# A change to a kernel

A Trainium2 kernel in raw Bass. Each change is traced through the code before it is run; then its result is given, and at the end why.

## The inputs

From the reference program:

~~~python
D_MODEL = 1024
BATCH = 1
SEQ = 512
DEPTH = 1
CHUNK = 64
LEFT_CHUNKS = 8
BAND = (LEFT_CHUNKS + 1) * CHUNK
N_HEADS = 8
HEAD_DIM = 64
D_ATTN = N_HEADS * HEAD_DIM
D_CONV = 512
CONV_K = 31
MAX_REL = 128
D_FF = 2816
FFN_CONV_K = 3
EPS = 1e-6
NEG_INF = -1e30
IN_WIDTHS = (D_ATTN, D_ATTN, D_ATTN, D_CONV, D_CONV, D_MODEL, D_MODEL)
D_IN = D_ATTN * 3 + D_CONV * 2 + D_MODEL * 2
N_MEM = 256
R_HEAD = 64
R_HEADS = D_MODEL // R_HEAD
R_WIDTH = R_HEADS * R_HEAD
R_LORA_W = 64
R_LORA_A = 64
R_LORA_G = 160
LNX_EPS = 64e-5
N_HEADS_2 = 16
N_KV = 4
N_HG = N_HEADS_2 // N_KV
CMP_BLOCK = 32
CMP_STRIDE = 16
CMP_HIDDEN = 256
SEL_BLOCK = 64
SEL_TOPK = 16
WINDOW = 512
Q_BLOCK = 32
FORCE_SCORE = 1e4
REL_BUCKETS = 32
REL_MAX_DIST = 128
CA_HEADS = 4
CA_HEAD_DIM = D_MODEL // CA_HEADS
CONV_W = 3
NORM_EPS = 1e-6
QK_EPS = 1e-6
RWKV_COLS = 3 * R_WIDTH + R_LORA_W + R_LORA_A + R_LORA_G
NSA_KV = N_KV * HEAD_DIM
NSA_COLS = N_HEADS_2 * HEAD_DIM + 6 * NSA_KV + 3 * N_HEADS_2
def setup_inputs(seed=0):
    out = dict(first_inputs(seed))
    for name, value in second_inputs(seed + 1).items():
        if name != "x":
            out[name + "_2"] = value
    return out
def setup_inputs(seed=0):
    import zlib
    import numpy as np
    out = dict(_drawn_inputs(seed))
    spreads = {}
    factors = {'b_ada': 2.892,
     'b_in': 7.749,
     'b_dw_conv': 7.42,
     'b_conv_ln': 8.0,
     'b_conv_o': 8.0,
     'b_dw_ffn': 8.0,
     'rel_bias_2': 64.0,
     'norm_mix_2': 4.876,
     'rwkv_w2_2': 23.049,
     'rwkv_a0_2': 4.537,
     'rwkv_kk_2': 64.0,
     'rwkv_ka_2': 8.0,
     'rwkv_lnx_w_2': 64.0,
     'rwkv_lnx_b_2': 64.0,
     'nsa_q_gain_2': 64.0,
     'nsa_k_gain_2': 64.0,
     'cmp_pe_k_2': 64.0,
     'cmp_pe_v_2': 29.672,
     'norm_cross_2': 33.752,
     'norm_mem_2': 39.551,
     'ca_q_gain_2': 38.569,
     'ca_k_gain_2': 43.718,
     'norm_ffn_2': 33.664,
     'ffn_conv_b_2': 47.088,
     'cmp_w1_k_2': 3.88,
     'cmp_w2_k_2': 3.86,
     'cmp_w1_v_2': 3.45,
     'cmp_w2_v_2': 2.901}
    for name, (base, spread) in spreads.items():
        noise = np.random.default_rng([zlib.crc32(name.encode()), seed]).standard_normal(out[name].shape)
        drawn = base * np.exp(spread * noise) if base else spread * noise
        out[name] = __import__('jax').numpy.asarray(drawn.astype(out[name].dtype))
    for name, factor in factors.items():
        out[name] = (out[name] * factor).astype(out[name].dtype)
    return out
~~~

## The kernel

This version passes the check below. Parts that the changes do not touch are left out, as marked.

~~~python
from collections import namedtuple
from contextlib import ExitStack
import numpy as np
import concourse.bass as bass
from concourse import mybir
ALU = mybir.AluOpType
ACT = mybir.ActivationFunctionType
F32 = mybir.dt.float32
F32R = mybir.dt.float32r
AX_X = mybir.AxisListType.X
P = 128
S = 512
D = 1024
DT = D // P
DH = 64
D_FF = 2816
FT = D_FF // P
NEG = -1e30
EPS = 1e-6
CHUNK = 64
H1 = 8
CONV_K = 31
# ... lines 23 to 25 left out
H2, N_KV = 16, 4
HG = H2 // N_KV
BUCKETS = 32
CMP_BLOCK, CMP_STRIDE = 32, 16
# ... lines 30 to 32 left out
N_MEM = 256
LINE = 640
W_SLOTS = 4
# ... lines 36 to 42 left out
ADA_FIRST, ADA_LATE = 16, 32
U0 = {}
N_RING = 0
for _name, _n in STREAM:
    U0[_name] = N_RING
# ... lines 48 to 66 left out
C0 = {}
N_COLS = 0
for _name, _n in COLUMNS:
    C0[_name] = N_COLS
# ... lines 71 to 78 left out
def norm_steps(n):
    return dict(pe=n, act=n + 1, dve=n + 2)
def turn_steps(n):
    return dict(pe=n, act=n)
FFN1 = dict(ev=2 * FT, conv=FT, tap=2 * FT, gelu=FT, dve=2 * FT, prod=FT)
FFN2 = dict(ev=2 * FT, conv=FT, tap=FT, gelu=FT, dve=FT, prod=FT)
NORM_SPLIT = dict(pe=DT, act=2 * DT + 1, dve=2 * DT + 2)
# ... lines 86 to 93 stand in the diff
    ("norm_r", norm_steps(DT)), ("rlora", dict(ev=3, act=3)), ("rprep", dict()), ("rchunks", dict()),
    ("nsa", dict(ev=20)),
    ("cmp_k", dict()), ("cmp", dict(pe=6, act=6)), ("nturn", turn_steps(4)), ("cmp_p", dict()), ("attend2", dict(pair=H2 // 2 * 4 * 2)),
# ... lines 97 to 103 stand in the diff
_values = {name: 0 for name in COUNTERS}
N_ENDS = 0
for _name, _steps in STAGES:
    BASE[_name] = Base(N_ENDS, **_values)
    N_ENDS += _name not in RUN_ON
    for _k, _v in _steps.items():
        _values[_k] += _v
def build_program(nc, stream, cols, const, onehot, c_rows, x_t, mem_t, line1, table2, w2a2, g2, cmp_w2, out, scratch, rows):
    with ExitStack() as ctx:
        def sb(name, shape):
            return ctx.enter_context(nc.sbuf_tensor(name, shape, F32))
        def sem(name):
            return ctx.enter_context(nc.semaphore(name))
        X = sb("X", [P, DT, S])
        h_at = nc.sbuf_base
        H = sb("H", [P, DT, S])
        W = sb("W", [P, W_SLOTS, D])
        PRM = sb("PRM", [P, N_COLS])
        ZERO = sb("ZERO", [P, 8])
        CON = sb("CON", [P, N_CONST])
        SQ = sb("SQ", [P, 4, S])
        ST = sb("ST", [P, 2, S])
        MOD = sb("MOD", [P, 48])
        GM = sb("GM", [P, 5 * DT])
        OMU = sb("OMU", [P, 28])
        DEC = sb("DEC", [P, DT, S // CHUNK])
        GT = sb("GT", [P, S // P, 3 * H2])
        CW2 = sb("CW2", [P, 2, P + DH])
        TAB = sb("TAB", [BUCKETS, H2])
        SM = sb("SM", [P, 64])
        SEL = sb("SEL", [P, P])
        big_at = nc.sbuf_base
        BIG = sb("BIG", [P, 68, S])
        HR = nc.alloc_sbuf_tensor_at("HR", [P, DT, S], F32R, offset=h_at)
        psum = [ctx.enter_context(nc.psum_tensor(f"bank{b}", [P, S], F32)) for b in range(8)]
        def prm(name, j=0, n=1):
            return PRM[:, C0[name] + j:C0[name] + j + n]
        def con(name, n=None, lo=0, hi=P):
            width = dict(CONSTS)[name]
            return CON[lo:hi, K0[name]:K0[name] + (n or width)]
        s_prm = sem("params_loaded")
        s_x = sem("x_loaded")
        w_full = [sem(f"w_full{j}") for j in range(W_SLOTS)]
        unit_done = sem("unit_done")
        s_ev = sem("banks_read")
        s_act = sem("act_step")
        s_dve = sem("dve_step")
        s_pe = sem("pe_step")
        s_bar = sem("stage_end")
        p_sc = sem("pair_scores_ready")
        p_max = sem("pair_max_ready")
# ... lines 155 to 160 left out
        p_out = [sem(f"pair_output_copied{c}") for c in range(2)]
# ... lines 162 to 168 left out
        s_glu = sem("gate_ready")
# ... lines 170 to 178 left out
        s_hlow = sem("mixer_input_low_ready")
        s_mem = sem("mem_loaded")
# ... lines 181 to 187 stand in the diff
        s_rows = sem("bias_rows_stored")
        s_small = sem("small_weights_loaded")
        s_lora = sem("lora_loaded")
        s_bias2 = sem("bias2_loaded")
        s_line2 = sem("bias2_line")
# ... lines 193 to 211 left out
        s_sel = sem("selector_steps")
# ... lines 213 to 238 left out
        x_rec = sem("query_reciprocal_ready")
        x_q = sem("query_normed")
# ... lines 241 to 248 stand in the diff
        z_rec = sem("cross_reciprocals_ready")
        z_nrm = sem("cross_probs_scaled")
# ... lines 251 to 268 left out
                self.inc(ins)
                eng.wait_ge(self.s, self.n)
# ... lines 271 to 283 stand in the diff
        def pe_project(pe, stage, rhs, n_units, width=S):
            base = BASE[stage]
            e0 = base.ev
            with pe.Fori(0, n_units // 4) as i:
                for j in range(4):
                    pe_unit(pe, stage, 0, j, i, 4, rhs, psum[j][:, 0:width], 4 * i + (e0 + j - 3))\
                        .then_inc(unit_done, 1)
        def act_project(act, stage, dst, n_units, bias=None, func=ACT.Identity, width=S):
# ... lines 292 to 299 left out
        def split_weights(pool, stage, first=0, last=None, freed=None):
            n = dict(STREAM)[stage]
            u0, p0 = U0[stage], 2 * SPLIT0[stage]
            def one(j, i=None, per=1):
                u = u0 + j
                slot, half = u % W_SLOTS, u % S_SLOTS
                at = 0 if i is None else per * i
                pool.wait_ge(w_full[slot], 16 * (u // W_SLOTS + 1) + (0 if i is None else 16 * (per // W_SLOTS) * i))
                pool.wait_ge(unit_done, at + (u - S_SLOTS + 1) if freed is None else freed)
                nc.gpsimd.tensor_tensor(WH[:, half, :], W[:, slot, :], ZERO[:, 0:1].to_broadcast([P, D]), ALU.add)\
                    .then_inc(s_split, 1)
                pool.wait_ge(s_split, 2 * at + (p0 + 2 * j + 1))
                nc.gpsimd.tensor_tensor(WL[stage][half], W[:, slot, :], WH[:, half, :], ALU.subtract)\
                    .then_inc(s_split, 1)
            if last is not None:
                for j in range(first, last):
                    one(j)
                return
            with pool.Fori(0, n // W_SLOTS) as i:
                for j in range(W_SLOTS):
                    one(j, i, W_SLOTS)
            for j in range(n // W_SLOTS * W_SLOTS, n):
                one(j)
# ... lines 323 to 328 left out
        def pe_unit_split(pe, stage, j, i, per, hi, lo, bank, ev_wait, first=0, ready=None):
# ... lines 330 to 343 left out
        def act_norm_hi(act, stage, hi, shift=None):
# ... lines 345 to 349 left out
        def dve_norm_lo(dve, stage, hi, lo, shift=None):
# ... lines 351 to 359 left out
        def act_hi(act, hi, src):
            for k, dst in enumerate(hi):
                nc.scalar.activation(dst, src[k], ACT.Copy).then_inc(s_act, 1)
        def dve_lo(dve, first, hi, src, lo):
            for k, dst in enumerate(lo):
                dve.wait_ge(s_act, first + k + 1)
                nc.vector.tensor_tensor(dst, src[k], hi[k], ALU.subtract).then_inc(s_dve, 1)
        def pe_norm(pe, stage, n, width=S):
            base = BASE[stage]
            for k in range(n):
                pe.wait_ge(s_act, base.act + k + 1)
                nc.tensor.matmul(psum[7][:, 0:width], con("ones"), SQ[:, k % 4, 0:width],
                                 start=(k == 0), stop=(k == n - 1)).then_inc(s_pe, 1)
        def act_norm(act, stage, src, n, width=S):
            base = BASE[stage]
            for k in range(n):
                if k >= 4:
                    act.wait_ge(s_pe, base.pe + k - 3)
                nc.scalar.activation(SQ[:, k % 4, 0:width], src[:, k, 0:width], ACT.Square).then_inc(s_act, 1)
            act.wait_ge(s_dve, base.dve + 1)
            nc.scalar.activation(ST[:, 1, 0:width], ST[:, 0, 0:width], ACT.Sqrt).then_inc(s_act, 1)
        def dve_rstd(dve, stage, n, width=S):
# ... lines 382 to 388 left out
        def dve_norm(dve, stage, src, dst, gain, n, shift=None, width=S):
            base = BASE[stage]
            dve_rstd(dve, stage, n, width)
            for k in range(n):
                nc.vector.scalar_tensor_tensor(dst[:, k, 0:width], src[:, k, 0:width], gain[:, k:k + 1],
                                               ST[:, 0, 0:width], ALU.mult, ALU.mult).then_inc(s_dve, 1)
            if shift is not None:
                for k in range(n):
                    dve.wait_ge(s_dve, base.dve + 2 + k + 1)
                    nc.vector.tensor_scalar_add(dst[:, k, 0:width], dst[:, k, 0:width], shift[:, k:k + 1])
# ... lines 399 to 407 left out
        def pe_turn(pe, stage, blocks):
            base = BASE[stage]
            for b, four in enumerate(blocks):
                if b >= 4:
                    pe.wait_ge(s_act, base.act + b - 3)
                for q, src in enumerate(four):
                    last = nc.tensor.transpose(psum[b % 4][:, q * P:(q + 1) * P], src, con("ident"))
                last.then_inc(s_pe, 1)
        def act_turn(act, stage, dsts):
            base = BASE[stage]
            for b, dst in enumerate(dsts):
                act.wait_ge(s_pe, base.pe + b + 1)
                n = dst.shape[-1] if len(dst.shape) == 2 else dst.shape[-1] * dst.shape[-2]
                src = psum[b % 4][:, 0:n]
                if len(dst.shape) == 3:
# ... lines 423 to 429 stand in the diff
                    u = units[i]
                    for c in range(2):
                        if i >= 2:
# ... lines 433 to 438 stand in the diff
                        pe.wait_ge(p_nrm, 2 * (a0 + j) + c + 1)
                        if j >= 1:
                            pe.wait_ge(p_pt[c], a0 + j)
                        for b in range(units[j]["nk"] // P):
                            last = nc.tensor.transpose(psum[4 + c][:, b * P:(b + 1) * P],
                                                       PB[stage][j % 4][c][:, b * P:(b + 1) * P], con("ident"))
                        last.then_inc(p_tr, 1)
                if i >= SUM:
                    j = i - SUM
                    u = units[j]
                    bank = psum[6 + u["pair"] % 2]
                    if u["first"]:
                        if u["pair"] >= 2:
                            for done in p_out:
                                pe.wait_ge(done, BASE_OUT[stage] + u["pair"] - 1)
                        if blocks is not None:
                            for c in range(2):
                                v, p = blocks(u["pair"], c)
                                nc.tensor.matmul(bank[DH * c:DH * (c + 1), :], v, p, start=True, stop=False)
                    for copied in p_pt:
                        pe.wait_ge(copied, a0 + j + 1)
                    for b in range(u["nk"] // P):
                        for c in range(2):
                            last = nc.tensor.matmul(bank[DH * c:DH * (c + 1), u["cols"]], u["v"][c][b],
                                                    PT[stage][j % 2][c][:, b * P:(b + 1) * P],
# ... lines 464 to 470 stand in the diff
                    j = i - TURN
                    w = units[j]["nk"]
                    act.wait_ge(p_tr, 2 * (a0 + j) + 1)
                    if j >= 2:
                        act.wait_ge(p_pv, a0 + j - 1)
                    nc.scalar.activation(PT[stage][j % 2][0][:, 0:w], psum[4][:, 0:w], ACT.Copy).then_inc(p_pt[0], 1)
                if i < n:
                    w = units[i]["nk"]
                    for c in range(2):
                        m = 2 * (i % 4) + c
                        act.wait_ge(p_max, 2 * (a0 + i) + c + 1)
# ... lines 482 to 487 stand in the diff
        def dve_pairs(dve, stage, units, out):
            a0, n = BASE[stage].pair, len(units)
            def scores(i, c):
                u = units[i]
# ... lines 492 to 495 left out
                nc.vector.tensor_tensor_reduce(PB[stage][i % 4][c][:, 0:w], psum[2 * (i % 2) + c][:, 0:w], u["bias"][c],
                                               -1.0, 3.0e38, ALU.add, ALU.min, SM[:, m:m + 1]).then_inc(p_max, 1)
            for i in range(n + SUM + 2):
                if i < n:
                    scores(i, 0)
                if 1 <= i < n + 1:
                    m = 2 * ((i - 1) % 4)
                    dve.wait_ge(p_exp, 2 * (a0 + i))
                    nc.vector.reciprocal(SM[:, 16 + m:18 + m], SM[:, 8 + m:10 + m]).then_inc(p_rec, 1)
                if i < n:
                    scores(i, 1)
                if TURN <= i < n + TURN:
                    j = i - TURN
                    w = units[j]["nk"]
# ... lines 510 to 512 left out
                    nc.vector.tensor_copy(PT[stage][j % 2][1][:, 0:w], psum[5][:, 0:w]).then_inc(p_pt[1], 1)
# ... lines 514 to 520 stand in the diff
                for c in range(2):
                    m = 16 + 2 * (i % 4) + c
                    p = PB[stage][i % 4][c][:, 0:u["nk"]]
                    if u["gate"] is None:
                        ins = nc.gpsimd.tensor_scalar(p, p, SM[:, m:m + 1], None, ALU.mult)
# ... lines 526 to 531 stand in the diff
            dve.wait_ge(p_out[0], pair + 1)
            nc.vector.tensor_tensor(OT1P[1][pair], psum[6 + pair % 2][:, :], OT1P[0][pair], ALU.subtract)\
                .then_inc(p_out[1], 1)
        def half_out2(pair, c):
            h = 2 * HG * (pair // HG) + HG * c + pair % HG
            lo = DH * (h % 2)
            return OT2[h // 2][lo:lo + DH, :], psum[6 + pair % 2][DH * c:DH * (c + 1), :]
        def act_out2(act, pair):
            nc.scalar.activation(*half_out2(pair, 0), ACT.Copy).then_inc(p_out[0], 1)
        def dve_out2(dve, pair):
            nc.vector.tensor_copy(*half_out2(pair, 1)).then_inc(p_out[1], 1)
        def pe_blocks(pe):
            for qi in range(S // P):
                for c in range(2):
                    for p in range(2):
                        for hg in range(HG):
                            lo = DH * c
                            at = (qi * 8 + HG * p + hg) % 16 * 32
# ... lines 550 to 558 left out
                        last = nc.tensor.transpose(psum[4 + 2 * c + p][:, qi * P:(qi + 1) * P], src, con("ident"))
# ... lines 560 to 568 left out
        def dve_blocks(dve):
# ... lines 570 to 607 left out
            for c in range(2):
                dve.wait_ge(b_dve, 27 + c)
                for p in range(2):
# ... lines 611 to 613 left out
                    last = V.tensor_tensor(f, rec, GT[:, :, 3 * h:3 * (h + HG):3], ALU.mult)
# ... lines 615 to 618 left out
        def pe_mix(pe, stage, per, gates, pair_a, pair_b):
            base = BASE[stage]
            e0 = base.ev
            def made(first):
                return lambda k: pe.wait_ge(s_dve, base.dve + first + k + 1)
            for n in range(DT):
                bk = [psum[4 * (n % 2) + q][:, :] for q in range(4)]
# ... lines 626 to 631 stand in the diff
                else:
                    pe_unit_split(pe, stage, u + 1, 0, 0, *pair_a, bk[1], None, ready=None if n else made(0))\
# ... lines 634 to 637 left out
        def late_loads(act, n):
            if n:
                act.wait_ge(s_late, 4 * n)
            for j in range(4):
                act.dma_start(AW[:, j, :], stream[ADA_FIRST + 4 * n + j]).then_inc(late_full[j], 16)
        def late_modulation(dve, n):
            for j in range(4):
                dve.wait_ge(late_full[j], 16 * (n + 1))
                at = ADA_FIRST + 4 * n + j
                nc.vector.scalar_tensor_tensor(AW[:, j, :], AW[:, j, :], 1.0, CB, ALU.mult, ALU.mult,
                                               accum_out=MOD[:, at:at + 1]).then_inc(s_late, 1)
        def act_mix(act, stage, per, bias_a, bias_b, y, hi):
# ... lines 650 to 657 left out
            for n in range(DT):
                act.wait_ge(s_ev, e0 + n - 1)
                for h, bias in enumerate((bias_a, bias_b)):
                    act.wait_ge(unit_done, u0 + per * n + 2 * h + 1)
                    b = 0.0 if bias is None else PRM[:, C0["b_in"] + bias + n:C0["b_in"] + bias + n + 1]
                    nc.scalar.activation(SQ[:, 2 * (n % 2) + h, :], psum[4 * (n % 2) + 2 * h][:, :], ACT.Sigmoid,
                                         bias=b).then_inc(s_glu, 1)
# ... lines 665 to 783 left out
        h_tiles = [H[:, k, :] for k in range(DT)]
        h_lo = [HR[:, k, :] for k in range(DT)]
# ... lines 786 to 796 left out
        for name, at, stages in (("WL_A", 60, ("mix1", "mixo1", "up1", "down1", "up2", "down2")),
                                 ("WL_N", 36, ("nsa",))):
# ... lines 799 to 802 left out
        H1P = rtiles(46, 8, "H1_HI"), h_lo
# ... lines 804 to 812 left out
        Q1, K1, V1 = BIG[:, 0:4, :], BIG[:, 4:8, :], BIG[:, 8:12, :]
        VT1 = BIG[:, 12:16, :]
        LEAD = 32
        GPAD = LEAD + S
        GLU = BIG[:, 16:21, :].rearrange("p a b -> p (a b)")[:, 0:4 * GPAD].rearrange("p (a b) -> p a b", b=GPAD)
        CV = BIG[:, 21:25, :]
        CVP = rtiles(16, 4, "CV_HI"), rtiles(21, 4, "CV_LO")
# ... lines 820 to 863 left out
        CB = BIG[:, 58:60, :].rearrange("p a b -> p (a b)")
        AW = BIG[:, 33:41, :].rearrange("p a b -> p (a b)").rearrange("p (s d) -> p s d", s=4)
        MP = [BIG[:, 2 + 2 * k:4 + 2 * k, :].rearrange("p a b -> p (a b)") for k in range(2)]
        units1 = []
# ... lines 868 to 1127 left out
            nc.tensor.matmul(psum[7][:, :], con("ones", lo=DH, hi=DH + 1), RROW, start=True, stop=True).then_inc(n_rstd, 1)
# ... lines 1129 to 1264 left out
                nc.tensor.matmul(psum[bank][:, 0:width], con("ones"), SQ[:, n % 4, 0:width], start=first, stop=last)\
# ... lines 1266 to 1542 left out
        def _(pool):
            pool.memset(ZERO[:, :], 0.0).then_inc(s_pool, 1)
            pool.wait_ge(s_pool, 1)
            pool.memset(ZERO[:, 1:2], EPS).then_inc(s_pool, 1)
            pool.memset(ZERO[:, 2:3], LNX_EPS).then_inc(s_pool, 1)
            pool.dma_start(CB, c_rows[:, :]).then_inc(s_c, 16)
            pool.dma_start(X[:], x_t.rearrange("(k p) t -> p k t", p=P)).then_inc(s_x, 16)
# ... lines 1550 to 1552 left out
            line = BIG[0:H1, 42:44, :].rearrange("p a b -> p (a b)")
            pool.dma_start(line[:, 383:383 + 257], line1[:, :]).then_inc(s_line, 16)
            pool.wait_ge(s_line, 16)
            pool.tensor_copy(line[:, 0:383], line[:, 383:384].to_broadcast([H1, 383])).then_inc(s_pool, 1)
# ... lines 1557 to 1562 stand in the diff
            pool.dma_start(BIAS1[:, :, :], rows[0:H1].rearrange("h p m -> p h m")).then_inc(s_bias, 16)
            pool.wait_ge(s_bias, 16)
            pool.memset(BIAS1[0:CHUNK, :, S - CHUNK:S], NEG).then_inc(s_pool, 1)
# ... lines 1566 to 1576 stand in the diff
            split_weights(pool, "down1")
            pool.wait_ge(s_bar, 3 * (BASE["norm_r"].index))
            pool.dma_start(LR[:, 0, :], w2a2[:, :]).then_inc(s_lora, 16)
            pool.wait_ge(s_bar, 3 * (BASE["rchunks"].index))
            pool.dma_start(LR[:, 1, :], g2[:, 0, :]).then_inc(s_lora, 16)
            pool.dma_start(LR[0:32, 2, :], g2[0:32, 1, :]).then_inc(s_lora, 16)
            pool.wait_ge(s_bar, 3 * (BASE["nsa"].index))
            split_weights(pool, "nsa")
            pool.wait_ge(s_bar, 3 * (BASE["nsa"].index + 1))
            pool.dma_start(BIAS2[:, :, :], rows[H1:H1 + H2].rearrange("h p m -> p h m")).then_inc(s_bias2, 16)
            pool_pairs(pool, "attend2", units2)
            pool.wait_ge(s_bar, 3 * (BASE["attend2"].index + 1))
# ... lines 1589 to 1597 left out
        def _(pe):
            pe.wait_ge(s_small, 48)
            nc.tensor.matmul(psum[1][0:H2, :], TAB[:, :], BIG[0:BUCKETS, 41, :], start=True, stop=True)\
                .then_inc(s_hot, 1)
# ... lines 1602 to 1627 stand in the diff
            pe_project_split(pe, "mixo1", *Y1P, DT)
            stage_end(pe, "mixo1")
            pe_norm(pe, "post_mix", DT)
# ... lines 1631 to 1704 left out
        def _(act):
# ... lines 1706 to 1752 stand in the diff
            stage_end(act, "mixo1")
            act_norm(act, "post_mix", Z1, DT)
            stage_end(act, "post_mix")
            act_norm(act, "norm_ffn1", X, DT)
# ... lines 1757 to 1784 left out
            for g in range(N_KV):
                lo = DH * (g % 2)
# ... lines 1787 to 1818 left out
        def _(dve):
            V = nc.vector
# ... lines 1821 to 1827 stand in the diff
            V.memset(BIG[DH:DH + 1, 64, 16:P:32], 1.0).then_inc(s_sel, 1)
# ... lines 1829 to 1897 stand in the diff
            dve.wait_ge(s_mod, 1)
            V.tensor_tensor(GM[:, 16:24], MOD[:, 16:24], prm("g_post_mix", 0, 8), ALU.mult)
            V.scalar_tensor_tensor(GM[:, 24:32], MOD[:, 32:40], 1.0, prm("g_pre_ffn", 0, 8), ALU.add, ALU.mult)
            V.tensor_tensor(GM[:, 32:40], MOD[:, 40:48], prm("g_post_ffn", 0, 8), ALU.mult)
# ... lines 1902 to 1929 left out
            for g in range(N_KV):
                lo = DH * (g % 2)
# ... lines 1932 to 2040 left out
        "b_ada": col(one["b_ada"]), "b_in": col(one["b_in"]), "w_dw_conv": taps(one["w_dw_conv"]),
# ... lines 2042 to 2071 left out
~~~

## The check

Each version is built for the chip and then run in the instruction-level simulator with its race detector on. The run must end, and the outputs must be finite and agree with the reference within bounds. A version can fail by a data race, a semaphore race, a deadlock, NaN or inf, wrong values, a read of memory that it has not written, or a refusal by the build. The simulator fills memory that was never written with NaN and refuses most reads of bytes that still belong to an earlier tile. The race detector takes semaphore waits and drains, with what follows from them, as order. Queue order serves between TensorE's matmuls and transposes, except in the row-tile case below; on another engine it does not order a compute instruction's write after an earlier compute instruction's read, whatever the distance. It also counts as data races, when nothing orders them, two engines on one PSUM bank and 32-partition quadrant, reads included; two matmuls from different row tiles of one tiling mode into one bank and quadrant; and two Pool instructions in which different Q7 cores both read or both write the same 16 partitions, the cores being counted from each operand's start partition. A wait on an engine's compute instruction covers its earlier compute instructions. Most reads of SBUF or PSUM bytes last written under another tensor's name are refused, padding included.

## Change 1, to the kernel above

~~~diff
--- before.py
+++ after.py
@@ -86,8 +86,7 @@
 MIX = dict(ev=DT, glu=2 * DT, dve=3 * DT, act=DT)
 MIX2 = dict(ev=DT, glu=2 * DT, dve=5 * DT, act=3 * DT)
 STAGES = [
-    ("ada", dict(act=1, dve=1, ev=4)), ("norm_x", norm_steps(DT)), ("glu", dict(ev=8, glu=4)),
-    ("qkv", dict(ev=12, act=DT)), ("turn_v", turn_steps(4)), ("ln", dict(pe=2, act=13, dve=15)),
+    ("ada", dict(act=1, dve=1, ev=4)), ("glu", dict(ev=8, glu=4)), ("qkv", dict(ev=12, act=DT)),
     ("attend1", dict(pair=H1 // 2 * 4)), ("mix1", MIX), ("mixo1", dict(ev=8)),
     ("post_mix", norm_steps(DT)), ("norm_ffn1", NORM_SPLIT), ("up1", FFN1), ("down1", dict()),
     ("post_ffn1", norm_steps(DT)),
@@ -97,7 +96,7 @@
     ("mix2", MIX2), ("cross", dict(ev=24)), ("cao", dict(ev=8)), ("norm_f", NORM_SPLIT), ("up2", FFN2),
     ("down2", dict()),
 ]
-RUN_ON = ("ada", "mix2", "cross")
+RUN_ON = ("ada", "glu", "qkv", "attend1", "mix2", "cross")
 COUNTERS = ("act", "dve", "pe", "ev", "pair", "glu", "tap", "conv", "gelu", "prod")
 Base = namedtuple("Base", ("index",) + COUNTERS)
 BASE = {}
@@ -181,7 +180,26 @@
         s_c = sem("c_loaded")
         s_hot = sem("bias2_products")
         s_chain = sem("vector_chain")
-        s_cv = sem("taps_done")
+        s_cv = [sem(f"taps_done{j}") for j in range(4)]
+        f_pad = sem("conv_padding_ready")
+        f_sq = sem("first_squares_ready")
+        f_sum = sem("first_squares_summed")
+        f_root = sem("first_root_ready")
+        f_rec = sem("first_reciprocal_ready")
+        f_hat = sem("first_norm_ready")
+        f_h = sem("first_input_ready")
+        l_sum = sem("conv_sums_ready")
+        l_mean = sem("conv_mean_ready")
+        l_cent = sem("conv_centred")
+        l_sq = sem("conv_squared")
+        l_root = sem("conv_deviation_ready")
+        l_rec = sem("conv_reciprocal_ready")
+        l_norm = sem("conv_normed")
+        l_act = sem("conv_activated")
+        l_hi = sem("conv_high_ready")
+        l_lo = sem("conv_low_ready")
+        v_tr = sem("values_turned")
+        v_c = sem("turned_values_copied")
         s_blk = sem("blocks_ready")
         s_tap0 = sem("line_ready")
         s_pool = sem("pool_step")
@@ -241,8 +259,8 @@
         x_kroot = sem("key_root_ready")
         x_krec = sem("key_reciprocal_ready")
         x_k = sem("key_normed")
-        x_vt = sem("values_turned")
-        x_vc = sem("turned_values_copied")
+        x_vt = sem("cross_values_turned")
+        x_vc = sem("cross_turned_values_copied")
         z_sc = sem("cross_scores_ready")
         z_max = sem("cross_max_ready")
         z_exp = sem("cross_probs_ready")
@@ -271,13 +289,15 @@
         def stage_end(eng, stage):
             eng.drain().then_inc(s_bar, 1)
             eng.wait_ge(s_bar, 3 * (BASE[stage].index + 1))
-        def pe_unit(pe, stage, n, j, i, per, rhs, bank, ev_wait, lo=0):
+        def pe_unit(pe, stage, n, j, i, per, rhs, bank, ev_wait, lo=0, ready=None):
             u = U0[stage] + j
             slot = u % W_SLOTS
             pe.wait_ge(w_full[slot], 16 * (u // W_SLOTS + 1) + (per // W_SLOTS) * 16 * i)
             if ev_wait is not None:
                 pe.wait_ge(s_ev, ev_wait)
             for k, r in enumerate(rhs):
+                if ready is not None:
+                    ready(k)
                 last = nc.tensor.matmul(bank, W[:, slot, (lo + k) * P:(lo + k + 1) * P], r,
                                         start=(k == 0), stop=(k == len(rhs) - 1))
             return last
@@ -423,7 +443,7 @@
                     src = src.rearrange("p (a b) -> p a b", b=dst.shape[-1])
                 nc.scalar.activation(dst, src, ACT.Copy).then_inc(s_act, 1)
         TURN, SUM = 3, 4
-        def pe_pairs(pe, stage, units, blocks=None):
+        def pe_pairs(pe, stage, units, blocks=None, first=None):
             a0, n = BASE[stage].pair, len(units)
             for i in range(n + SUM):
                 if i < n:
@@ -433,6 +453,8 @@
                             pe.wait_ge(p_max, 2 * (a0 + i - 2) + c + 1)
                         nc.tensor.matmul(psum[2 * (i % 2) + c][:, 0:u["nk"]], u["q"][c], u["k"][c], start=True,
                                          stop=True).then_inc(p_sc, 1)
+                if i == 1 and first is not None:
+                    first(pe)
                 if TURN <= i < n + TURN:
                     j = i - TURN
                     for c in range(2):
@@ -464,7 +486,7 @@
                                                     start=(blocks is None and b == 0),
                                                     stop=(b == u["nk"] // P - 1 and (blocks is None or u["last"])))
                     last.then_inc(p_pv, 1)
-        def act_pairs(act, stage, units, out):
+        def act_pairs(act, stage, units, out, first=None):
             a0, n = BASE[stage].pair, len(units)
             for i in range(n + SUM + 2):
                 if TURN <= i < n + TURN:
@@ -482,6 +504,8 @@
                         nc.scalar.activation(PB[stage][i % 4][c][:, 0:w], PB[stage][i % 4][c][:, 0:w], ACT.Exp,
                                              scale=-1.0, bias=SM[:, m:m + 1], accum_out=SM[:, 8 + m:9 + m])\
                             .then_inc(p_exp, 1)
+                if i == 1 and first is not None:
+                    first(act)
                 if i >= SUM + 2 and units[i - SUM - 2]["last"]:
                     act.wait_ge(p_pv, a0 + i - SUM - 1)
                     out(act, units[i - SUM - 2]["pair"])
@@ -514,7 +538,7 @@
                 if i >= SUM + 2 and units[i - SUM - 2]["last"]:
                     dve.wait_ge(p_pv, a0 + i - SUM - 1)
                     out(dve, units[i - SUM - 2]["pair"])
-        def pool_pairs(pool, stage, units):
+        def pool_pairs(pool, stage, units, between=None):
             a0 = BASE[stage].pair
             for i, u in enumerate(units):
                 pool.wait_ge(p_rec, a0 + i + 1)
@@ -526,6 +550,162 @@
                     else:
                         ins = nc.gpsimd.tensor_scalar(p, p, SM[:, m:m + 1], u["gate"][c], ALU.mult, ALU.mult)
                     ins.then_inc(p_nrm, 1)
+                if between is not None:
+                    between(i)
+        def pe_values1(pe):
+            pe.wait_ge(l_mean, 1)
+            pe.wait_ge(l_root, 1)
+            for t in range(4):
+                for j in range(4):
+                    last = nc.tensor.transpose(psum[4 + t][:, j * P:(j + 1) * P], V1[:, j, t * P:(t + 1) * P], con("ident"))
+                last.then_inc(v_tr, 1)
+            pe.wait_ge(v_c, 4)
+        def act_values1(act):
+            for t in range(4):
+                act.wait_ge(v_tr, t + 1)
+                nc.scalar.activation(VT1[:, t, :], psum[4 + t][:, :], ACT.Copy).then_inc(v_c, 1)
+        def pe_front(pe):
+            for k in range(DT):
+                pe.wait_ge(f_sq, k + 1)
+                nc.tensor.matmul(psum[7][:, :], con("ones"), SQ[:, k % 4, :], start=(k == 0), stop=(k == DT - 1))\
+                    .then_inc(f_sum, 1)
+            base = BASE["glu"]
+            for u in range(8):
+                if u == 1:
+                    pe.wait_ge(s_tap0, 1)
+                if u == 2:
+                    pe.wait_ge(s_sel, 5)
+                pe_unit(pe, "glu", 0, u, 0, 0, h_tiles, psum[u % 4][:, :], base.ev + u - 3 if u >= 4 else None,
+                        ready=None if u else lambda k: pe.wait_ge(f_h, k + 1)).then_inc(unit_done, 1)
+            base = BASE["qkv"]
+            for u in range(12):
+                pe_unit(pe, "qkv", 0, u, 0, 0, h_tiles, psum[u % 4][:, :], base.ev + u - 3).then_inc(unit_done, 1)
+                if u == 6:
+                    for k in range(4):
+                        pe.wait_ge(s_cv[k], CONV_K)
+                        last = nc.tensor.matmul(psum[6][:, :], con("ones"), CV[:, k, :], start=(k == 0), stop=(k == 3))
+                    last.then_inc(l_sum, 1)
+                if u == 8:
+                    pe.wait_ge(f_root, 1)
+                    for k in range(4):
+                        pe.wait_ge(l_sq, k + 1)
+                        last = nc.tensor.matmul(psum[7][:, :], con("ones"), SQ[:, k, :], start=(k == 0), stop=(k == 3))
+                    last.then_inc(l_sum, 1)
+            pe.wait_ge(s_ev, base.ev + 12)
+            pe.wait_ge(s_pool, 5)
+        def act_front(act):
+            base = BASE["glu"]
+            act.wait_ge(s_x, 16)
+            for k in range(DT):
+                if k >= 4:
+                    act.wait_ge(f_sum, k - 3)
+                nc.scalar.activation(SQ[:, k % 4, :], X[:, k, :], ACT.Square).then_inc(f_sq, 1)
+            act.wait_ge(f_sum, DT)
+            act.wait_ge(s_pool, 3)
+            nc.scalar.activation(ST[:, 1, :], psum[7][:, :], ACT.Sqrt, scale=1.0 / D, bias=ZERO[:, 1:2]).then_inc(f_root, 1)
+            act.wait_ge(s_sel, 4)
+            nc.scalar.activation(SEL[:, :], psum[2][:, 0:P], ACT.Copy).then_inc(s_sel, 1)
+            act.wait_ge(s_ev, 4)
+            for k in range(DT):
+                act.wait_ge(f_hat, k + 1)
+                nc.scalar.activation(H[:, k, :], H[:, k, :], ACT.Identity, scale=GM[:, 8 + k:9 + k], bias=MOD[:, k:k + 1])\
+                    .then_inc(f_h, 1)
+            line2 = BIG[0:H2, 44:46, :].rearrange("p a b -> p (a b)")
+            act.wait_ge(s_tap0, 2)
+            act.dma_start(scratch[1, 0:H2, :], line2[:, 0:LINE]).then_inc(s_line2, 16)
+            for g in range(4):
+                act.wait_ge(unit_done, U0["glu"] + 2 * g + 2)
+                if g >= 2:
+                    act.wait_ge(s_ev, base.ev + 2 * (g - 1))
+                nc.scalar.activation(SQ[:, 2 + g % 2, :], psum[2 * (g % 2) + 1][:, :], ACT.Sigmoid, bias=prm("b_in", 16 + g))\
+                    .then_inc(s_glu, 1)
+            act.wait_ge(s_line2, 16)
+            act.wait_ge(f_h, DT)
+            act_hi(act, H1P[0], h_tiles)
+            act.wait_ge(s_ev, BASE["qkv"].ev)
+            for j in range(12):
+                act.wait_ge(unit_done, U0["qkv"] + j + 1)
+                nc.scalar.activation(BIG[:, j, :], psum[j % 4][:, :], ACT.Identity, scale=DH ** -0.5 if j < 4 else 1.0,
+                                     bias=prm("b_in", j)).then_inc(s_ev, 1)
+                if j == 7:
+                    for k in range(4):
+                        act.wait_ge(l_cent, k + 1)
+                        nc.scalar.activation(SQ[:, k, :], CV[:, k, :], ACT.Square).then_inc(l_sq, 1)
+                if j == 9:
+                    act.wait_ge(l_sum, 2)
+                    nc.scalar.activation(ST[:, 1, :], psum[7][:, :], ACT.Sqrt, scale=1.0 / 512, bias=ZERO[:, 1:2])\
+                        .then_inc(l_root, 1)
+            for k in range(4):
+                act.wait_ge(l_norm, k + 1)
+                nc.scalar.activation(CV[:, k, :], CV[:, k, :], ACT.Silu, bias=prm("b_conv_ln", k)).then_inc(l_act, 1)
+            for k in range(4):
+                act.wait_ge(l_act, k + 1)
+                nc.scalar.activation(CVP[0][k], CV[:, k, :], ACT.Copy).then_inc(l_hi, 1)
+        def dve_front(dve):
+            V = nc.vector
+            base = BASE["glu"]
+            def modulate(n):
+                dve.wait_ge(w_full[n % W_SLOTS], 16 * (n // W_SLOTS + 1))
+                if n >= 2:
+                    dve.wait_ge(unit_done, n - 1)
+                V.scalar_tensor_tensor(MP[n % 2], W[:, n % W_SLOTS, :], 1.0, CB, ALU.mult, ALU.mult, accum_out=MOD[:, n:n + 1])\
+                    .then_inc(unit_done, 1)
+            for n in range(8):
+                modulate(n)
+            dve.wait_ge(f_root, 1)
+            V.reciprocal(ST[:, 0, :], ST[:, 1, :]).then_inc(f_rec, 1)
+            dve.wait_ge(f_rec, 1)
+            for k in range(DT):
+                V.tensor_tensor(H[:, k, :], X[:, k, :], ST[:, 0, :], ALU.mult).then_inc(f_hat, 1)
+                modulate(8 + k)
+            dve.wait_ge(unit_done, ADA_FIRST)
+            V.tensor_tensor(MOD[:, 0:16], MOD[:, 0:16], prm("b_ada", 0, 16), ALU.add).then_inc(s_dve, 1)
+            dve.wait_ge(s_dve, 1)
+            V.scalar_tensor_tensor(GM[:, 8:16], MOD[:, 8:16], 1.0, prm("g_pre_mix", 0, 8), ALU.add, ALU.mult)\
+                .then_inc(s_ev, 4)
+            line2 = BIG[0:H2, 44:46, :].rearrange("p a b -> p (a b)")
+            dve.wait_ge(s_hot, 1)
+            V.tensor_copy(line2[:, 0:S], psum[1][0:H2, :]).then_inc(s_tap0, 1)
+            V.memset(line2[:, S:LINE], NEG).then_inc(s_tap0, 1)
+            def gate(g):
+                dve.wait_ge(s_glu, base.glu + g + 1)
+                V.scalar_tensor_tensor(GLU[:, g, LEAD:GPAD], psum[2 * (g % 2)][:, :], prm("b_in", 12 + g), SQ[:, 2 + g % 2, :],
+                                       ALU.add, ALU.mult).then_inc(s_ev, 2)
+                dve.wait_ge(s_ev, base.ev + 2 * g + 2)
+                V.tensor_scalar(CV[:, g, :], GLU[:, g, LEAD - CONV_K + 1:LEAD - CONV_K + 1 + S],
+                                prm("w_dw_conv", g * CONV_K), prm("b_dw_conv", g), ALU.mult, ALU.add).then_inc(s_cv[g], 1)
+            def taps_on(n, *channels):
+                with dve.Fori(1, n + 1) as t:
+                    for j, at in channels:
+                        dve.wait_ge(s_cv[j], t + (at - 1))
+                        V.scalar_tensor_tensor(CV[:, j, :], GLU[:, j, bass.ds(LEAD - CONV_K + at + t, S)],
+                                               PRM[:, bass.ds(C0["w_dw_conv"] + j * CONV_K + at - 1 + t, 1)], CV[:, j, :],
+                                               ALU.mult, ALU.add).then_inc(s_cv[j], 1)
+            dve.wait_ge(f_pad, 1)
+            gate(0)
+            taps_on(14, (0, 1))
+            gate(1)
+            taps_on(10, (0, 15), (1, 1))
+            gate(2)
+            taps_on(6, (0, 25), (1, 11), (2, 1))
+            gate(3)
+            taps_on(14, (1, 17), (2, 7), (3, 1))
+            taps_on(10, (2, 21), (3, 15))
+            taps_on(6, (3, 25))
+            dve.wait_ge(l_sum, 1)
+            V.tensor_scalar(ST[:, 0, :], psum[6][:, :], 1.0 / 512, None, ALU.mult).then_inc(l_mean, 1)
+            dve.wait_ge(l_mean, 1)
+            for k in range(4):
+                V.tensor_tensor(CV[:, k, :], CV[:, k, :], ST[:, 0, :], ALU.subtract).then_inc(l_cent, 1)
+            dve.wait_ge(l_root, 1)
+            V.reciprocal(ST[:, 0, :], ST[:, 1, :]).then_inc(l_rec, 1)
+            dve.wait_ge(l_rec, 1)
+            for k in range(4):
+                V.scalar_tensor_tensor(CV[:, k, :], CV[:, k, :], prm("g_conv_ln", k), ST[:, 0, :], ALU.mult, ALU.mult)\
+                    .then_inc(l_norm, 1)
+            for k in range(4):
+                dve.wait_ge(l_hi, k + 1)
+                V.tensor_tensor(CVP[1][k], CV[:, k, :], CVP[0][k], ALU.subtract).then_inc(l_lo, 1)
         def act_out1(act, pair):
             nc.scalar.activation(OT1P[0][pair], psum[6 + pair % 2][:, :], ACT.Copy).then_inc(p_out[0], 1)
         def dve_out1(dve, pair):
@@ -626,6 +806,10 @@
                 u = per * n
                 pe_unit_split(pe, stage, u, 0, 0, *gates, bk[0], e0 + n - 1).then_inc(unit_done, 1)
                 if per == 3:
+                    if n == 0:
+                        for done in p_out:
+                            pe.wait_ge(done, H1 // 2)
+                        pe.wait_ge(l_lo, 4)
                     pe_unit_split(pe, stage, u + 1, 0, 0, *pair_a, bk[1], None)
                     pe_unit_split(pe, stage, u + 1, 0, 0, *pair_b, bk[3], None, first=4).then_inc(unit_done, 1)
                     pe_unit_split(pe, stage, u + 2, 0, 0, *gates, bk[2], None).then_inc(unit_done, 1)
@@ -1557,6 +1741,7 @@
             pool.wait_ge(s_pool, 4)
             pool.dma_start(scratch[0, 0:H1, :], line[:, 0:LINE]).then_inc(s_line, 16)
             pool.wait_ge(s_line, 32)
+            pool.wait_ge(f_h, DT)
             toeplitz = bass.AP(tensor=scratch.tensor, offset=P - 1, ap=[[LINE, H1], [-1, P], [1, S]])
             pool.dma_start(rows[0:H1], toeplitz).then_inc(s_rows, 16)
             pool.wait_ge(s_rows, 16)
@@ -1566,11 +1751,15 @@
             pool.wait_ge(s_line2, 16)
             toeplitz2 = bass.AP(tensor=scratch.tensor, offset=H2 * LINE + P - 1, ap=[[LINE, H2], [-1, P], [1, S]])
             pool.dma_start(rows[H1:H1 + H2], toeplitz2).then_inc(s_rows, 16)
-            pool.wait_ge(s_bar, 3 * (BASE["qkv"].index + 1))
-            for k in range(DT):
-                nc.gpsimd.tensor_tensor(h_lo[k], h_tiles[k], H1P[0][k], ALU.subtract).then_inc(s_hlow, 1)
-            pool_pairs(pool, "attend1", units1)
-            split_weights(pool, "mix1")
+            split_weights(pool, "mix1", 0, 2)
+            pool.wait_ge(unit_done, U0["qkv"] + 12)
+            pool.wait_ge(s_act, BASE["qkv"].act + DT)
+            def input_low(i):
+                if i % 2:
+                    k = i // 2
+                    nc.gpsimd.tensor_tensor(h_lo[k], h_tiles[k], H1P[0][k], ALU.subtract).then_inc(s_hlow, 1)
+            pool_pairs(pool, "attend1", units1, input_low)
+            split_weights(pool, "mix1", 2, 24)
             split_weights(pool, "mixo1")
             pool.wait_ge(s_rows, 32)
             split_weights(pool, "up1")
@@ -1602,26 +1791,9 @@
             pe.wait_ge(s_prm, 32)
             pe.wait_ge(s_sel, 3)
             nc.tensor.matmul(psum[2][:, 0:P], BIG[:, 64, 0:P], con("blk"), start=True, stop=True).then_inc(s_sel, 1)
-            pe_norm(pe, "norm_x", DT)
-            stage_end(pe, "norm_x")
-            pe_project(pe, "glu", h_tiles, 8)
-            stage_end(pe, "glu")
-            pe_project(pe, "qkv", h_tiles, 12)
-            stage_end(pe, "qkv")
-            pe_turn(pe, "turn_v", [[V1[:, j, t * P:(t + 1) * P] for j in range(4)] for t in range(4)])
-            stage_end(pe, "turn_v")
-            base = BASE["ln"]
-            for k in range(4):
-                last = nc.tensor.matmul(psum[6][:, :], con("ones"), CV[:, k, :], start=(k == 0), stop=(k == 3))
-            last.then_inc(s_pe, 1)
-            for k in range(4):
-                pe.wait_ge(s_act, base.act + k + 1)
-                last = nc.tensor.matmul(psum[7][:, :], con("ones"), SQ[:, k, :], start=(k == 0), stop=(k == 3))
-            last.then_inc(s_pe, 1)
-            stage_end(pe, "ln")
-            pe.wait_ge(s_pool, 5)
-            pe_pairs(pe, "attend1", units1)
-            stage_end(pe, "attend1")
+            pe_front(pe)
+            pe_pairs(pe, "attend1", units1, first=pe_values1)
+            pe.wait_ge(p_max, 2 * len(units1))
             pe.wait_ge(s_hlow, DT)
             pe_mix(pe, "mix1", 3, H1P, OT1P, CVP)
             stage_end(pe, "mix1")
@@ -1706,47 +1878,8 @@
             act.wait_ge(s_prm, 32)
             act.wait_ge(s_c, 16)
             nc.scalar.activation(CB, CB, ACT.Silu).then_inc(s_act, 1)
-            act.wait_ge(s_x, 16)
-            act_norm(act, "norm_x", X, DT)
-            act.wait_ge(s_sel, 4)
-            nc.scalar.activation(SEL[:, :], psum[2][:, 0:P], ACT.Copy)
-            line2 = BIG[0:H2, 44:46, :].rearrange("p a b -> p (a b)")
-            act.wait_ge(s_tap0, 2)
-            act.dma_start(scratch[1, 0:H2, :], line2[:, 0:LINE]).then_inc(s_line2, 16)
-            stage_end(act, "norm_x")
-            base = BASE["glu"]
-            with act.Fori(0, 2) as i:
-                for j in range(2):
-                    act.wait_ge(unit_done, 4 * i + (U0["glu"] + 2 * j + 2))
-                    act.wait_ge(s_ev, 4 * i + (base.ev + 2 * j))
-                    nc.scalar.activation(SQ[:, 2 + j, :], psum[2 * j + 1][:, :], ACT.Sigmoid,
-                                         bias=PRM[:, bass.ds(C0["b_in"] + 16 + j + 2 * i, 1)]).then_inc(s_glu, 1)
-            stage_end(act, "glu")
-            act_hi(act, H1P[0], h_tiles)
-            base = BASE["qkv"]
-            for j in range(12):
-                act.wait_ge(unit_done, U0["qkv"] + j + 1)
-                nc.scalar.activation(BIG[:, j, :], psum[j % 4][:, :], ACT.Identity, scale=DH ** -0.5 if j < 4 else 1.0,
-                                     bias=prm("b_in", j)).then_inc(s_ev, 1)
-            stage_end(act, "qkv")
-            act_turn(act, "turn_v", [VT1[:, t, :] for t in range(4)])
-            stage_end(act, "turn_v")
-            base = BASE["ln"]
-            for k in range(4):
-                act.wait_ge(s_dve, base.dve + 2 + k)
-                nc.scalar.activation(SQ[:, k, :], CV[:, k, :], ACT.Square).then_inc(s_act, 1)
-            act.wait_ge(s_dve, base.dve + 6)
-            nc.scalar.activation(ST[:, 1, :], ST[:, 0, :], ACT.Sqrt).then_inc(s_act, 1)
-            for k in range(4):
-                act.wait_ge(s_dve, base.dve + 8 + k)
-                nc.scalar.activation(CV[:, k, :], CV[:, k, :], ACT.Silu, bias=prm("b_conv_ln", k)).then_inc(s_act, 1)
-            for k in range(4):
-                act.wait_ge(s_act, base.act + 5 + k + 1)
-                nc.scalar.activation(CVP[0][k], CV[:, k, :], ACT.Copy).then_inc(s_act, 1)
-            stage_end(act, "ln")
-            act.wait_ge(s_line2, 16)
-            act_pairs(act, "attend1", units1, act_out1)
-            stage_end(act, "attend1")
+            act_front(act)
+            act_pairs(act, "attend1", units1, act_out1, first=act_values1)
             act_mix(act, "mix1", 3, 20, 28, Y1, Y1P[0])
             stage_end(act, "mix1")
             act_project(act, "mixo1", Z1, DT)
@@ -1821,7 +1954,7 @@
             steps = Steps(s_chain)
             dve.wait_ge(s_prm, 32)
             V.tensor_scalar(OMU[:, :], prm("mu", 0, 28), -1.0, 1.0, ALU.mult, ALU.add)
-            V.memset(GLU[:, :, 0:LEAD], 0.0)
+            V.memset(GLU[:, :, 0:LEAD], 0.0).then_inc(f_pad, 1)
             V.memset(BIG[:, 64, 0:P], 0.0).then_inc(s_sel, 1)
             dve.wait_ge(s_sel, 1)
             V.memset(BIG[0:1, 64, 0:P:32], 1.0).then_inc(s_sel, 1)
@@ -1829,69 +1962,8 @@
             V.tensor_scalar(prm("q_gain"), prm("q_gain"), DH ** -0.5, None, ALU.mult)
             V.tensor_scalar(prm("b_in", 0, 4), prm("b_in", 0, 4), DH ** -0.5, None, ALU.mult)
             dve.wait_ge(s_act, 1)
-            def modulate(j, i=None):
-                dve.wait_ge(w_full[j], 16 if i is None else 16 * i + 16)
-                if i is not None:
-                    dve.wait_ge(unit_done, W_SLOTS * i + (j - 1))
-                elif j >= 2:
-                    dve.wait_ge(unit_done, j - 1)
-                at = MOD[:, j:j + 1] if i is None else MOD[:, bass.ds(W_SLOTS * i + j, 1)]
-                V.scalar_tensor_tensor(MP[j % 2], W[:, j, :], 1.0, CB, ALU.mult, ALU.mult, accum_out=at)\
-                    .then_inc(unit_done, 1)
-            for j in range(W_SLOTS):
-                modulate(j)
-            with dve.Fori(1, ADA_FIRST // W_SLOTS) as i:
-                for j in range(W_SLOTS):
-                    modulate(j, i)
-            dve.wait_ge(unit_done, ADA_FIRST)
-            V.tensor_tensor(MOD[:, 0:16], MOD[:, 0:16], prm("b_ada", 0, 16), ALU.add).then_inc(s_dve, 1)
-            dve.wait_ge(s_dve, 1)
-            V.scalar_tensor_tensor(GM[:, 8:16], MOD[:, 8:16], 1.0, prm("g_pre_mix", 0, 8), ALU.add, ALU.mult)\
-                .then_inc(s_ev, 4)
-            dve.wait_ge(s_ev, 4)
-            line2 = BIG[0:H2, 44:46, :].rearrange("p a b -> p (a b)")
-            dve.wait_ge(s_hot, 1)
-            V.tensor_copy(line2[:, 0:S], psum[1][0:H2, :]).then_inc(s_tap0, 1)
-            V.memset(line2[:, S:LINE], NEG).then_inc(s_tap0, 1)
-            dve_norm(dve, "norm_x", X, H, GM[:, 8:16], DT, MOD[:, 0:8])
-            stage_end(dve, "norm_x")
-            base = BASE["glu"]
-            with dve.Fori(0, 2) as i:
-                for j in range(2):
-                    dve.wait_ge(s_glu, 2 * i + (base.glu + j + 1))
-                    V.scalar_tensor_tensor(GLU[:, 2 * i + j, LEAD:GPAD], psum[2 * j][:, :],
-                                           PRM[:, bass.ds(C0["b_in"] + 12 + j + 2 * i, 1)], SQ[:, 2 + j, :],
-                                           ALU.add, ALU.mult).then_inc(s_ev, 2)
-            stage_end(dve, "glu")
-            for j in range(4):
-                V.tensor_scalar(CV[:, j, :], GLU[:, j, LEAD - CONV_K + 1:LEAD - CONV_K + 1 + S],
-                                prm("w_dw_conv", j * CONV_K), prm("b_dw_conv", j), ALU.mult, ALU.add).then_inc(s_cv, 1)
-            with dve.Fori(1, CONV_K) as t:
-                for j in range(4):
-                    dve.wait_ge(s_cv, 4 * t + (j - 3))
-                    V.scalar_tensor_tensor(CV[:, j, :], GLU[:, j, bass.ds(LEAD - CONV_K + 1 + t, S)],
-                                           PRM[:, bass.ds(C0["w_dw_conv"] + j * CONV_K + t, 1)], CV[:, j, :],
-                                           ALU.mult, ALU.add).then_inc(s_cv, 1)
-            stage_end(dve, "qkv")
-            stage_end(dve, "turn_v")
-            base = BASE["ln"]
-            dve.wait_ge(s_pe, base.pe + 1)
-            V.tensor_scalar(ST[:, 0, :], psum[6][:, :], 1.0 / 512, None, ALU.mult).then_inc(s_dve, 1)
-            dve.wait_ge(s_dve, base.dve + 1)
-            for k in range(4):
-                V.tensor_tensor(CV[:, k, :], CV[:, k, :], ST[:, 0, :], ALU.subtract).then_inc(s_dve, 1)
-            dve.wait_ge(s_pe, base.pe + 2)
-            V.tensor_scalar(ST[:, 0, :], psum[7][:, :], 1.0 / 512, EPS, ALU.mult, ALU.add).then_inc(s_dve, 1)
-            dve.wait_ge(s_act, base.act + 5)
-            V.reciprocal(ST[:, 0, :], ST[:, 1, :]).then_inc(s_dve, 1)
-            dve.wait_ge(s_dve, base.dve + 7)
-            for k in range(4):
-                V.scalar_tensor_tensor(CV[:, k, :], CV[:, k, :], prm("g_conv_ln", k), ST[:, 0, :], ALU.mult,
-                                       ALU.mult).then_inc(s_dve, 1)
-            dve_lo(dve, base.act + 9, CVP[0], [CV[:, k, :] for k in range(4)], CVP[1])
-            stage_end(dve, "ln")
+            dve_front(dve)
             dve_pairs(dve, "attend1", units1, dve_out1)
-            stage_end(dve, "attend1")
             dve_mix(dve, "mix1", 3, Y1, "b_conv_o", *Y1P)
             dve.wait_ge(s_late, ADA_LATE)
             V.tensor_tensor(MOD[:, 16:48], MOD[:, 16:48], prm("b_ada", 16, 32), ALU.add).then_inc(s_mod, 1)
~~~

### Trace

1. Hunks in order.
   - STAGES drops norm_x, turn_v and ln; RUN_ON gains glu, qkv and attend1.
   - About twenty semaphores are added: `s_cv` becomes four, plus f_*, l_* and v_*. Two cross semaphores are renamed.
   - `pe_unit` gains `ready`; the pair functions gain `first`/`between`.
   - New front functions use SQ, ST, H, MOD, GM, GLU, CV, CVP, SEL and banks 0–7.
   - `pe_mix` gains waits on `p_out` and `l_lo`.
   - Pool gains a wait on `f_h`, splits mix1 as 0–2 and 2–24, and forms h_lo between pairs.
   - The PE, ACT and DVE bodies lose their barriers up to mix1.

2. Stage counts. `N_ENDS += _name not in RUN_ON` leaves ada, glu, qkv and attend1 unended, so mix1 has index 0 and its end waits for 3. Bases: ada gives act 1, dve 1, ev 4. So glu.ev=4, qkv.ev=12, mix1.ev=24, qkv.act=1, mix1.act=9. New `s_act` increments are one Silu plus eight from `act_hi`, 9 in all; `s_dve` gets one. The counts agree.

3. `unit_done`. DVE adds 16, PE 8 then 12. Can a PE increment meet a DVE wait early? PE unit 0 waits `f_h`; ACT's `f_h` follows `act.wait_ge(s_ev, 4)`, and that increment follows `dve.wait_ge(unit_done, ADA_FIRST)`. Ordered. `modulate(n)` waits `unit_done` n-1: n=2 waits 1, n=15 waits 14, so `MP[n % 2]` is always free.

4. First norm. SQ slots: k=4 waits `f_sum` 1, k=7 waits 4. ACT's root waits `f_sum` 8 and `s_pool` 3, so `ZERO[:, 1:2]` (second memset) is written. DVE reciprocal follows `f_root`, `f_hat` follows `f_rec`. ACT rewrites H[:, k] after `f_hat` k+1, with GM and MOD covered by `s_ev` 4. PE reads H[:, k] after `f_h` k+1.

5. glu banks. Unit 1 goes into bank 1, which held the bias product: DVE's copy raises `s_tap0` and PE waits 1. Unit 2 goes into bank 2, read into SEL: `pe.wait_ge(s_sel, 5)`, three memsets + PE + ACT = 5. Unit 4 waits `s_ev` 5, met at 6 when gate 0 ends; gate 0 itself waited for the sigmoid of bank 1, so banks 0 and 1 are both free. Unit 6 waits 7, met at 8. qkv u=0 waits 9, met at 10 (gate 2 read bank 0); u=2 waits 11, met at 12; u=4 waits 13, by ACT's first copy. ACT copies start after `s_ev` 12, so the two incrementers do not mix.

6. SQ 2 and 3. Sigmoid g=2 waits `base.ev + 2`, gate 0 done; g=3 waits gate 1. The later squares follow `s_ev` 12, all gates done. Slots 0 and 1 were last read by the norm matmuls, covered by `f_sum` 8.

7. Taps. Offset `LEAD - CONV_K + at + t`, weight `at - 1 + t`: at=1 gives tap t, as removed. Channel 0: 1–14, 15–24, 25–30. At (0,15), t=1 waits 15 and the count is 1+14. Channel 1: 1–10, 11–16, 17–30. Channel 2: 1–6, 7–20, 21–30. Channel 3: 1–14, 15–24, 25–30. Each semaphore ends at 31, and PE waits `CONV_K`. Every in-place CV write waits for the previous one, and GLU is covered by the `s_ev` wait inside `gate`.

8. Is there a cycle between PE, ACT and DVE? PE after u=6 waits for taps; DVE taps need only gates, whose sigmoids need glu units. u=7 then issues; ACT j=7 needs unit 7 only, then waits `l_cent`, which needs `l_sum` 1. PE after u=8 (`s_ev` 17, ACT j=4) waits `l_sq`, raised after j=7. ACT j=9 needs unit 9, then `l_sum` 2, already issued. DVE waits `l_root`, then ACT waits `l_norm`, then DVE `l_hi`. No cycle.

9. ST and CV reuse without barriers. DVE's mean overwrites `ST[:, 0]` read by `f_hat`: `l_sum` follows `f_h`, which follows `f_hat`. The second reciprocal overwrites the mean read by the centring: `l_root` follows `l_sum` 2, `l_sq` 4, `l_cent` 4. ACT's rewrite of `ST[:, 1]` follows `f_hat`, later than `f_rec`. The centring overwrites CV after PE read it (`l_sum` 1); the scaling follows ACT's squares through `l_root`. CV_HI over GLU follows the last tap; CV_LO over CV follows `l_hi`. Closed.

10. Banks 6 and 7. Bank 7 is rewritten after `pe.wait_ge(f_root, 1)`. `pe_values1` writes banks 4–7 after `l_mean` and `l_root`. ACT copies each under `v_tr`, and PE holds until `v_c` 4 before its transposes into 4 and 5.

11. Start of attend1. PE waits `s_ev` 24 and `s_pool` 5. At i=1 it issues the scores of unit 1, then the value turn. ACT at i=1 first waits `p_max` 3 and 4; DVE gets there needing `p_exp` 2 from ACT i=0. So the turn is reached. Could PB share bytes with V1, now still live at i=0? The PB addresses are left out; printed ranges leave 25–33 untaken, but nothing settles it. PT's first writes come after `p_tr` at i=3, after `v_c`.

12. Pool. `split_weights(pool, "mix1", 0, 2)`: U0 is 16+8+12=36 if the ring follows that order. S_SLOTS is not shown; with two slots the waits are 35 and 36, qkv units that need nothing later from Pool. `s_pool` 5 precedes it. The slice 2–24 continues the same `s_split` numbering. WL at 60 clears MP, CB and H1_HI; WH's place is left out. `input_low`: 4·4=16 units, odd i 1…15 give k 0…7, so `s_hlow` reaches 8. h_lo overwrites H after qkv unit 12 and `s_act` 9, covering both readers.

13. Leaving attend1 without a barrier. PE waits `p_max` 32, freeing banks 0–3, then `s_hlow` 8. Before OT1P and CVP it waits `p_out` 4 on both and `l_lo` 4; n=1's banks 6 and 7 are then free, and 4 and 5 were covered by `p_pt`. ACT's late load into AW (33–41) starts after its last `p_pv` wait, which follows all scores, transposes and products, so any BIAS1 or PB there is dead. DVE's mix writes wait on gate products, by lines left out.

14. Remaining places. The DMA of line2 is covered by `act.wait_ge(s_line2, 16)` before later ACT work. DVE's scaling of `b_in` precedes the `s_ev` 4 increment. The Pool wait on `f_h` meets only ACT increments and ACT needs nothing from Pool beyond `s_pool` 3. References to removed stages in unseen lines cannot be checked. The new operands are legal: ACT and DVE on PSUM, Pool on SBUF only.

15. Weighing: every printed ordering closes. The riskiest new access is the in-place h_lo write over H during attend1, closed by `pool.wait_ge(unit_done, U0["qkv"] + 12)` with the `s_act` wait. The residue is hidden overlap of PB or WH with data now alive longer, which would be a race. The forecast is a pass.

Verdict before the run: it passes the check (chance of passing: 77 in 100).

### Result

The version passed the check. It also gave the right result on a Trainium2 chip.

## Why change 1 passed

A near version failed with a semaphore race:

~~~text
SemaphoreRace: Activation (I-11627) increments semaphore 107:banks_read from 12 to 13 and is not ordered after PE (I-1286)'s wait for it >= 11, which can be met by DVE (I-13809) (incremented it to 12) and also by this update: on hardware the wait may pass after either.
~~~

From that version to this one:

~~~diff
--- before.py
+++ after.py
@@ -623,4 +623,5 @@
             act.wait_ge(f_h, DT)
             act_hi(act, H1P[0], h_tiles)
+            act.wait_ge(s_ev, BASE["qkv"].ev)
             for j in range(12):
                 act.wait_ge(unit_done, U0["qkv"] + j + 1)
~~~

The weakest point is `s_ev` where its incrementer changes. With the end barriers gone, DVE adds 2 per `gate` (6, 8, 10, 12) and ACT then adds 1 per qkv copy. PE reads both through `base.ev + u - 3`: qkv unit 0 waits 9, unit 1 waits 10, unit 2 waits 11.

Unit 2 writes bank 2, which `gate(3)` reads before it raises 10 to 12. ACT's first copy needs only unit 0, and the 10 after `gate(2)` already lets that unit go. Without a further wait this copy could raise 10 to 11, and PE could overwrite bank 2 before `gate(3)` had read it.

`act.wait_ge(s_ev, BASE["qkv"].ev)` makes ACT wait for 12, so `gate(3)` is always what meets unit 2's wait.

The near version lacks that line alone. Its message names the PE wait for 11, the DVE increment to 12 and the ACT increment from 12 to 13. The only printed wait for 11 is unit 2's, so I-13809 is likely `gate(3)` and I-11627 likely the first copy. The deciding rule is the message's: an increment that a wait does not count but that can also meet it must be ordered after that wait or after the increments that it counts. The counts come from the code.

The trace in hindsight. Step 5 decided it: "u=2 waits 11, met at 12", then "ACT copies start after `s_ev` 12, so the two incrementers do not mix". The near version confirms that this wait is the one needed.

Step 14 is false in "ACT needs nothing from Pool beyond `s_pool` 3": ACT also waits for 16 on `s_c` and on `s_x`, and Pool issues the `s_x` load and the `CB` load. Pool issues both before its wait on `f_h`, so no cycle follows.

Steps 11 to 13 rest partly on left-out lines, among them the PB addresses, the number of split slots, the place of WH, the start of `act_mix` and DVE's mix writes. The pass settles the doubts about overlap and deadlock for the simulator; on the chip one right result was reported.

To carry over. When a barrier is removed and one semaphore's increments pass from one engine to another, list every wait near the handover value and check that each increment of the second engine that the wait does not count is ordered after the wait or after the increments that it counts.
